# A change to a kernel

A Trainium2 kernel in raw Bass. Each change is traced through the code before it is run; then its result is given, and at the end why.

## The inputs

From the reference program:

~~~python
D_MODEL = 1024
BATCH = 1
SEQ = 256
DEPTH = 1
PLE_DIM = 256
HEAD_DIM = 64
A_Q_HEADS = 8
A_KV_HEADS = 2
A_GROUP = A_Q_HEADS // A_KV_HEADS
A_WINDOW = 128
B_HEADS = 8
B_PATTERNS = ((128, 1), (512, 4), (2048, 16))
N_HEADS_TOTAL = A_Q_HEADS + B_HEADS
A_Q = A_Q_HEADS * HEAD_DIM
A_KV = A_KV_HEADS * HEAD_DIM
B_W = B_HEADS * HEAD_DIM
D_IN = A_Q + 2 * A_KV + 3 * B_W
D_MIX = A_Q + B_W
D_FF = 2816
NUM_BUCKETS = 32
MAX_DISTANCE = 2048
BLOCK = 128
EPS = 1e-6
NEG_INF = -1e30
DEPTH_2 = 2
CTX_LEN = 256
GRID_W = 64
N_HEADS = 8
N_KV_HEADS = 2
KV_GROUP = N_HEADS // N_KV_HEADS
HEAD_DIM_2 = 128
ATTN_WIDTH = N_HEADS * HEAD_DIM_2
KV_WIDTH = N_KV_HEADS * HEAD_DIM_2
ROPE_AXIS_DIM = HEAD_DIM_2 // 2
ROPE_THETA = 10000.0
Q_BLOCK = 128
HYENA_WIDTH = D_MODEL // 2
HYENA_PROJ = 3 * HYENA_WIDTH
SHORT_CONV = 3
FILTER_EMB = 33
FILTER_BANDS = (FILTER_EMB - 1) // 2
FILTER_HIDDEN = 64
FILTER_OUT_GAIN = 0.05
DECAY_TARGET = 1e-2
FAST_DECAY_PCT = 0.3
SLOW_DECAY_PCT = 1.5
def setup_inputs(seed=0):
    out = dict(first_inputs(seed))
    for name, value in second_inputs(seed + 1).items():
        if name != "x":
            out[name + "_2"] = value
    return out
def setup_inputs(seed=0):
    import zlib
    import numpy as np
    out = dict(_drawn_inputs(seed))
    spreads = {}
    factors = {'sinks': 8.0,
     'ffn2_post_g': 3.675,
     'ple_pre_g': 4.846,
     'ctx_2': 3.844,
     'b_mod_2': 4.042,
     'q_norm_2': 8.0,
     'k_norm_2': 8.0,
     'conv_b_2': 8.0,
     'filt_freq_2': 3.848}
    for name, (base, spread) in spreads.items():
        noise = np.random.default_rng([zlib.crc32(name.encode()), seed]).standard_normal(out[name].shape)
        drawn = base * np.exp(spread * noise) if base else spread * noise
        out[name] = jnp.asarray(drawn.astype(out[name].dtype))
    for name, factor in factors.items():
        out[name] = (out[name] * factor).astype(out[name].dtype)
    return out
~~~

## The kernel

This version passes the check below. Parts that the changes do not touch are left out, as marked.

~~~python
from contextlib import ExitStack
import numpy as np
import concourse.bass as bass
from concourse import mybir
F32 = mybir.dt.float32
F32R = mybir.dt.float32r
ALU = mybir.AluOpType
ACT = mybir.ActivationFunctionType
AX = mybir.AxisListType
P = 128
D = 1024
KT = D // P
TX = 256
TB = 2 * TX
DFF = 2816
FT = DFF // P
# ... lines 17 to 39 left out
def shape_tables():
# ... lines 41 to 57 left out
    col = np.tile(np.arange(64, dtype=np.float32), TX // 64)
# ... lines 59 to 90 left out
    at, used = {}, []
# ... lines 92 to 107 left out
FIRST, TOTAL = {}, 0
for _name, _n in STAGES:
    FIRST[_name] = TOTAL
# ... lines 111 to 139 left out
X_SHARED = (3, 5, 7)
# ... lines 141 to 152 stand in the diff
LATER_AT = 4
# ... lines 154 to 177 stand in the diff
    return sum(m not in ROWED for m in range(n_norm + 1))
def roots_done(n_norm, t=0):
    return sum(2 if m in ROWED else 1 for m in range(n_norm)) + 1 + t
def recips_done(n_norm, t=0):
    return sum(2 if m in ROWED or m in ROW_BANK else 1 for m in range(n_norm)) + 1 + t
def split_parts(c):
    return c + 1 + sum(h <= c for h in SPLIT_HALVES)
# ... lines 185 to 190 left out
def steps(eng, stage, body, tail=0, least=3):
    n, c0 = CHUNKS[stage], FIRST[stage]
    head = least + (n - least - tail) % 3
    turns = (n - head - tail) // 3
    if turns < 2 or stage in ("ffn1_dn", "b1_in", "ffn2_dn"):
        head, turns, tail = n, 0, 0
    for j in range(head):
        body(None, j, c0 + j)
    if turns:
        with eng.Fori(0, turns) as i:
            for u in range(3):
                body(i, head + u, c0 + head + u)
    for j in range(n - tail, n):
        body(None, j, c0 + j)
def two_blocks_kernel(nc, d):
    with ExitStack() as ctx:
        sems = {}
        def S(name):
            if name not in sems:
                sems[name] = ctx.enter_context(nc.semaphore(name))
            return sems[name]
        K = 1024
# ... lines 213 to 215 left out
        def at(name, shape, off, dt=F32):
            assert off + 4 * int(np.prod(shape[1:])) <= slab, name
            return nc.alloc_sbuf_tensor_at(name, shape, dt, offset=base + off)
# ... lines 219 to 239 left out
        A = 144 * K
        XS, CS, PST = at("XS", [P, 2, D], A), at("CS", [P, 2, D], A + 8 * K), at("PST", [P, 2, TX], A + 16 * K)
        GS = at("GS", [P, 4, P], A + 18 * K)
        HB1, HB2 = at("HB1", [P, FT, TX], A), at("HB2", [P, FT, TB], A)
        MRAW = [at(f"MRAW{i}", [P, 4, 512], off) for i, off in
                enumerate((A + 24 * K, A + 32 * K, A + 40 * K, 120 * K, 132 * K, 56 * K, 80 * K))]
        MROW = at("MROW", [P, 512], A + 24 * K)
        LRAW = [at(f"LRAW{n}", [P, 4, TX], off * K) for n, off in enumerate((120, 124, 128, 188))]
        LACC = [at(f"LACC{n}", [P, 4, TX], off * K) for n, off in enumerate((132, 136, 140, 176, 180, 184))]
        MROW1 = at("MROW1", [P, 512], 200 * K)
        SQ1, SQ2 = at("SQ1", [P, KT, TX], A), at("SQ2", [P, KT, TB], A)
# ... lines 251 to 297 left out
        PAR = at("PAR", [P, 4, P], 202 * K)
        SEL = PAR[:, 3, 32:71]
# ... lines 300 to 307 left out
        GM = sm("GM", [P, 2, 2, 8, 2])
        HG = sm("HG", [P, 2, 8])
        SC = sm("SC", [P, 4 + 8 * 32])
# ... lines 311 to 315 left out
        PS = ctx.enter_context(nc.psum_tensor("PS", [P, 8, 512], F32))
# ... lines 317 to 376 left out
        def acc(m, n):
            return PS[:, m, :] if n == TB else PS[:, m // 2, m % 2 * TX:m % 2 * TX + TX]
        def acc_ready(eng, stage, inst, m, n):
            banks = KT if n == TB else KT // 2
            b = m if n == TB else m // 2
            if b < banks - 1:
                eng.wait_ge(S("acc"), (0, 3, 6, 13)[inst] + b + 1)
            else:
                eng.wait_ge(S("pe_done"), FIRST[stage] + FT // 2)
# ... lines 386 to 392 left out
        def grouped_half(n_norm, v):
            a = TX if n_norm in COPIED else 64 * v
            return RT[:, a:a + 64]
        def spread_roots(n_norm):
# ... lines 397 to 403 stand in the diff
            for n, (dst, name) in enumerate(((FW[layer][0], "filt_w1_2"), (FW[layer][1], "filt_w2_2"), (FW[layer][2], "filt_w3_2"),
                                             (FW4[layer], "filt_w4_2"))):
                for t in range(2):
                    rows = slice(FH * t, FH * t + (FE if n == 0 else FH))
                    eng.dma_start(dst[rows, :], d[name][layer]).then_inc(S(("filter", "late")[layer]), 16)
            eng.dma_start(HBR[layer][:, :], d["hyena_bias_2"][layer:layer + 1, :]).then_inc(S(("filter", "late")[layer]), 16)
            eng.dma_start(DEC[layer][:, :, :], d["decay"].rearrange("(t p) n -> p t n", p=P))\
               .then_inc(S(("filter", "late")[layer]), 16)
        def dft_table(eng, sem):
            eng.dma_start(DFT[:, :, :], d["dft"].rearrange("(t p) n -> p t n", p=P)).then_inc(S(sem), 16)
        def load_rows(eng, name):
# ... lines 415 to 424 left out
        def _(sp):
            def load(i, c, src, dst, half=lambda ap, t: ap[:, t * (ap.shape[1] // 2):(t + 1) * (ap.shape[1] // 2), :]):
                if c >= RING:
                    sp.wait_ge(S("lo_done"), lin(i, 3, lo_parts(c - RING)))
                if c < HALVED:
                    for part, sem in enumerate((f"raw{c}", f"raw_end{c}")):
                        ks = slice(KT // 2 * part, KT // 2 * part + KT // 2)
                        for t in range(2):
                            sp.dma_start(half(dst(RAW[:, c, :]), t)[:, ks, :], half(src, t)[:, ks, :]).then_inc(S(sem), 16)
                    return
                for t in range(2):
                    sp.dma_start(half(dst(RAW[:, c % RING, :]), t), half(src, t)).then_inc(S(f"raw{c % RING}"), 16)
            def cols(w, n_first, k=KT, width=2 * P):
                return w.rearrange("(k p) n -> p k n", p=P)[:, :, bass.ds(n_first, width)]
# ... lines 439 to 453 stand in the diff
            def later_load(i):
                if i == 0:
                    sp.wait_ge(S("late"), FILTER_LOADS + 48)
                elif i >= LATER_RING:
                    sp.wait_ge(S("mod_acc"), later_steps(i - LATER_RING))
                r, half, k = LATER[i]
                src = d["w_mod_2"][1][P * k:P * k + P, 2048 * r:2048 * r + 2048]
                sp.dma_start(LRAW[i % LATER_RING][:, :, :], src.rearrange("p (b n) -> p b n", b=4)[:, :, TX * half:TX * half + TX])\
                  .then_inc(S(f"mod_raw{i % LATER_RING}"), 16)
# ... lines 463 to 466 left out
            def gate_up(stage, w, layer=None):
                view = w.rearrange("(k p) (t n) -> p k t n", p=P, t=2)
                def body(i, j, c):
                    load(i, c, view[:, :, :, bass.ds(lin(i, 3 * P, j * P), P)],
                         lambda r: r.rearrange("p (k t n) -> p k t n", k=KT, t=2), lambda ap, t: ap[:, :, t, :])
                    if layer == 0 and i is None and j == 2:
                        for name in PAR_AT:
                            if PAR_AT[name][0] == 0 and name != FIRST_GAIN:
                                load_rows(sp, name)
# ... lines 476 to 485 stand in the diff
                if layer is None and stage != "gu0":
                    steps(sp, stage, body)
                else:
                    for j in range(FT):
                        body(None, j, FIRST[stage] + j)
            def down(stage, w):
# ... lines 492 to 499 stand in the diff
                        later_loads(FT + j - 4)
                    if stage == "dn0" and i is None and j == FT // 2 - 2:
                        sp.wait_ge(S("h"), FT * 3)
                        sp.dma_start(HFK[:, :, :], tap_rows).then_inc(S("tables"), 16)
                        sp.dma_start(DFTK[:, :, :], d["dft"].rearrange("(t p) n -> p t n", p=P)[:, :, TX:TB]).then_inc(S("tables"), 16)
                steps(sp, stage, body, tail=2)
# ... lines 506 to 515 stand in the diff
                steps(sp, stage, body)
            def tables(layer):
                if layer == 0:
                    sp.wait_ge(S("xu"), 4 * KT - len(X_SHARED))
                    sp.wait_ge(S("xv"), len(X_SHARED))
                else:
                    sp.wait_ge(S("xd"), 2 * KT)
                sp.wait_ge(S("pe_done"), FIRST[f"win{layer}"])
                for dst, src in ((FOLD[:, :], d["fold"]), (UNFOLD[:, :, :], d["unfold"].rearrange("(t p) n -> p t n", p=P))):
                    sp.dma_start(dst, src).then_inc(S("tables"), 16)
                if layer == 1:
                    flat = KR[:, :, :, :].rearrange("p a b n -> p (a b n)")
                    sp.dma_start(flat, spectrum_rows.rearrange("p a n -> p (a n)")).then_inc(S("tables"), 16)
                sp.dma_start(ROPE[:, :, :], d["rope"]).then_inc(S("tables"), 16)
            x_rows = d["x"][0].rearrange("(t p) n -> p t n", p=P)
            for h, sem in enumerate(("in_x", "in_x_end")):
                sp.dma_start(XS[:, :, 512 * h:512 * h + 512], x_rows[:, :, 512 * h:512 * h + 512]).then_inc(S(sem), 16)
# ... lines 533 to 542 stand in the diff
            load(None, FIRST["ple_proj"], d["w_ple_proj"][0].rearrange("(k p) n -> p k n", p=P), by_k(2))
# ... lines 544 to 576 left out
        def _(pool):
# ... lines 578 to 588 left out
            def add_squares(count, n_norm):
                pool.wait_ge(S("n_sq"), squares_before(n_norm + 1))
                for r, w in enumerate((4, 2, 1)):
                    if r:
                        pool.wait_ge(S("n_pre"), 3 * count + r)
                    pool.tensor_tensor(SQ1[:, 0:w, :], SQ1[:, 0:w, :], SQ1[:, w:2 * w, :], ALU.add).then_inc(S("n_pre"), 1)
            add_squares(0, 0)
            pool.wait_ge(S("ext_ev"), 1)
            pool.dma_start(bias_rows, EXT[:, :]).then_inc(S("bias_out"), 16)
            pool.wait_ge(S("bias_out"), 16)
# ... lines 599 to 604 stand in the diff
                    pool.tensor_tensor(FWS[layer][:, r, :], FW4[layer][:, 0:HW], FW4[layer][:, HW:2 * HW], op).then_inc(S("f_w"), 1)
            def x_update(u, ks=range(KT)):
                for k in ks:
                    pool.wait_ge(S("xt"), KT * (u // 2) + k + 1)
                    pool.tensor_tensor(X[:, k, 0:TX], X[:, k, 0:TX], TU[:, k, :], ALU.add).then_inc(S("xu"), 1)
            def ctx_over_rms(inst):
# ... lines 611 to 616 stand in the diff
                pool.dma_start(KS[64 - 64 * h:128 - 64 * h, :], Z[64 * h:64 * h + 64, 4, :]).then_inc(S("ks"), 16)
# ... lines 618 to 652 left out
        def _(act):
# ... lines 654 to 670 left out
            def context_squares():
                act.wait_ge(S("c_ev"), 4)
# ... lines 673 to 675 left out
            def context_std():
                act.wait_ge(S("n_bcc"), 1)
                act.activation(CROOT, PS[:, 4, 0:64], ACT.Sqrt, scale=1.0 / D, bias=EPSC[:, 0:1]).then_inc(S("n_rtc"), 1)
            def context_his(ks):
                for k in ks:
# ... lines 681 to 690 stand in the diff
                act.activation(HA[layer][:, l, :], FU[layer][:, 1, :], ACT.Sin).then_inc(S("f_h"), 1)
            def down(stage, inst, hb, shi, n):
                def body(i, j, c):
                    if inst < 2 and j == FT // 2 - 1:
                        root_table()
                    split_w(i, c + AHEAD)
                    if i is not None or j + AHEAD < FT // 2:
                        split_h(i, inst, stage, j + AHEAD, hb, shi, n)
                    if inst == 1 and i is None and j == 0:
                        mod_rows()
                    if inst == 1 and j == 1:
                        context_squares()
                    if inst == 1 and j == 4:
                        context_std()
                    if inst == 1 and j in (7, 8):
                        context_his(range(4 * (j - 7), 4 * (j - 7) + 4))
                    if inst == 1 and j in (4, 6, 8):
                        filter_sine(0, j // 2 - 2)
                    if inst == 3 and i is None and j == 2:
                        stream_rows()
                steps(act, stage, body, tail=2)
# ... lines 712 to 733 left out
            def gained(name, ready):
                for k in range(KT):
                    ready(k)
                    act.activation(AHI1[:, k, :], X[:, k, 0:TX], ACT.Identity, scale=par(name, k)).then_inc(S("act_hi"), 1)
                for k in range(0, KT, 4):
                    act.activation(SQ1[:, k:k + 4, :], X[:, k:k + 4, 0:TX], ACT.Square).then_inc(S("n_sq"), 4)
            def silus1(stage, inst, pre):
                def low_part(i, j, c):
                    act.wait_ge(S("pe_done"), lin(i, 3, c + 1))
                    if inst or j >= RING:
                        act.wait_ge(S("h"), lin(i, 3, FT * inst + j - RING + 1))
                    act.activation(GU[:, j % RING, :, :], ringw(j)[:, :, TX:TB], ACT.Copy).then_inc(S("gu_lo"), 1)
                def body(i, j, c):
                    if i is None and j == FT - 1:
                        first_hidden(inst, HB1, SHI1, TX)
                    if i is None and j == 0:
                        split_w(i, c + AHEAD)
                        if inst == 0:
                            stream_squares()
                    if i is not None or j != 1:
                        low_part(i, j, c)
                        if i is not None or j < FT - 1:
                            split_w(i, c + AHEAD + 1)
                    if i is None and j == 0:
                        low_part(i, 1, c + 1)
                        split_w(i, c + AHEAD + 2)
                        norm_std(pre, 2)
                    act.wait_ge(S("gu"), lin(i, 3, FT * inst + j + 1))
                    act.activation(GU[:, j % RING, 0, :], GU[:, j % RING, 0, :], ACT.Silu).then_inc(S("sil"), 1)
                    if inst == 0 and i is None and j == 2:
                        act.wait_ge(S("par_ev"), 3)
                        act.wait_ge(S("const"), 2)
                        for v, name in enumerate(("c_2", "c_ctx_2")):
                            act.activation(SC[:, 4:].rearrange("p (k n) -> p k n", n=32)[:, :, v], par(name, 0, 8), ACT.Silu)\
                               .then_inc(S("sc"), 1)
                    if inst == 0 and i is None and j == 3:
                        act.wait_ge(S("p_ev"), 1)
                        act.activation(PHI[:, :, :], P32[:, :, :], ACT.Copy).then_inc(S("p_hi"), 1)
                steps(act, stage, body, tail=1, least=6)
            act.dma_start(IDENT[:, :], d["ident"]).then_inc(S("in_x"), 16)
            act.dma_start(GS[0:KT, 0, :], d[FIRST_GAIN].rearrange("a n -> (a n)").rearrange("(r n) -> r n", n=P)).then_inc(S("in_x"), 16)
            def x_out(b):
                act.wait_ge(S("act_lo"), 2 * b + 2)
# ... lines 777 to 780 left out
            def first_gained(b):
                act.wait_ge(S("tr_x"), b + 1)
                for t in range(2):
                    act.activation(AHI1[:, 2 * b + t, :], PS[:, b, t * TX:t * TX + TX], ACT.Identity, scale=par(FIRST_GAIN, 2 * b + t))\
# ... lines 785 to 805 left out
            for inst, (pre, post) in enumerate(((0, 1), (4, 5))):
# ... lines 807 to 831 left out
                steps(act, "b1_in", project)
# ... lines 833 to 862 left out
                mixed_hi(1)
# ... lines 864 to 870 stand in the diff
                        split_w(None, FIRST["b1_out"] + j + AHEAD)
# ... lines 872 to 926 left out
            def ctx_modulated(inst, which, shift, ks=range(KT)):
                for k in ks:
                    act.wait_ge(S("xrc"), KT * inst + k + 1)
                    act.activation(SQ2[:, k, TX:TB], SQ2[:, k, TX:TB], ACT.Identity,
                                   scale=GM[:, layer, which, k, 1:2], bias=mod_tile(shift, k, 1)).then_inc(S("xmc"), 1)
# ... lines 932 to 937 left out
            for layer in range(2):
# ... lines 939 to 953 left out
                def hyena_tiles(q, m0):
                    if layer == 0 and m0 < HT:
                        act.wait_ge(S("y_tr"), 2)
                    for t in range(2):
                        m = m0 + t
                        act.activation(HY[:, m, 0:nt], win_out(layer, q)[:, t, :], ACT.Identity,
                                       scale=par("conv_w_2", 36 * layer + 12 + m), bias=par("conv_b_2", 12 * layer + m))\
# ... lines 961 to 1001 left out
                def exps(u):
# ... lines 1003 to 1005 left out
                    for t in range(2):
                        src = PS[:, 2 * s + t, :] if grp == 0 else PS[:, 2 * s, TX * t:TX * t + TX]
                        n = TB if grp == 0 else TX
                        col = h * tq + 2 * grp + t
# ... lines 1010 to 1149 left out
                            act.wait_ge(S("mod_acc"), later_steps(len(LATER) - 1))
# ... lines 1151 to 1189 left out
        def _(dve):
# ... lines 1191 to 1234 left out
            def later_sums(j):
                for i in range(3 * (j - LATER_AT), 3 * (j - LATER_AT) + 3):
                    if not 0 <= i < len(LATER):
                        continue
# ... lines 1239 to 1245 stand in the diff
                            dve.tensor_scalar(LACC[a][:, :, :], raw, col, None, ALU.mult).then_inc(S("mod_acc"), 1)
                            continue
                        dve.wait_ge(S("mod_acc"), later_steps(i - 2) - len(later_accs(i - 2)) + v + 1)
                        dve.scalar_tensor_tensor(out=LACC[a][:, :, :], in0=raw, scalar=col, in1=LACC[a][:, :, :],
                                                 op0=ALU.mult, op1=ALU.add).then_inc(S("mod_acc"), 1)
            def gain_columns(layer, w):
                first, name = ((8, "norm_mix_2"), (32, "norm_ffn_2"))[w]
                dve.scalar_tensor_tensor(out=GM[:, layer, w, :, :], in0=MOD[:, layer, first:first + 8, :], scalar=1.0,
                                         in1=over_tokens(par(name, 8 * layer, 8), 2), op0=ALU.add, op1=ALU.mult)
# ... lines 1255 to 1287 left out
            def down(stage, inst, hb, shi, slo, n):
                def body(i, j, c):
                    if inst != 2 or i is not None or j < FT // 2 - 1:
                        split_w(i, c + AHEAD)
                    if i is not None or j + AHEAD < FT // 2:
                        split_h(i, inst, j + AHEAD, hb, shi, slo, n)
                    if inst == 1 and j in (3, 5, 7):
                        network(0, j // 2 - 1)
                    if inst == 1 and j >= 9:
                        decay(0, j - 9)
                    if inst == 1 and i is None and j == 2:
                        mod_columns()
                    if inst == 1 and j == 4:
                        dve.wait_ge(S("mod_ev"), MAIN // 4)
                        gain_columns(0, 0)
                        gain_columns(0, 1)
                        dve.wait_ge(S("n_rtc"), 1)
                        dve.reciprocal(CROOT, CROOT).then_inc(S("n_rt2"), 1)
                    if inst == 1 and j in (6, 7):
                        context_scaled(range(4 * (j - 6), 4 * (j - 6) + 4))
                    if inst == 1 and j in (8, 9):
                        context_los(range(4 * (j - 8), 4 * (j - 8) + 4))
# ... lines 1310 to 1474 left out
                steps(dve, "b1_in", z_tiles)
# ... lines 1476 to 1603 left out
            for layer in range(2):
# ... lines 1605 to 1633 left out
                def tapped(q, m0):
                    n = HY_TURN[layer][q]
                    dve.wait_ge(S("hy_mid"), 12 * layer + 2 * n + 2)
                    for t in range(2):
                        m, turn = m0 + t, 24 * layer + 4 * n + 2 * t
# ... lines 1639 to 1705 left out
                def maxima(u):
# ... lines 1707 to 1712 left out
                    col = h * tq + 2 * grp
# ... lines 1714 to 1884 left out
                def unnormed(j):
# ... lines 1886 to 1892 left out
                    dve.scalar_tensor_tensor(out=HB2[:, j, 0:TX], in0=SIL[:, j, TX:TB], scalar=STD[:, 17 + 2 * j:18 + 2 * j],
# ... lines 1894 to 1903 stand in the diff
                        return
                    split_w(i, c + AHEAD)
                    if layer == 1:
                        dve.wait_ge(S("gu_lo"), lin(i, 3, 2 * FT + j + 1 - UNNORMED))
                        both = SIL[:, j % RING, :].rearrange("p (t n) -> p t n", t=2)
                        dve.tensor_tensor(both, ringw(j)[:, :, 0:TX], both, ALU.add).then_inc(S("gu_sum"), 1)
# ... lines 1910 to 1953 left out
        def _(pe):
# ... lines 1955 to 2088 left out
            def down(stage, inst, shi, slo):
                def body(i, j, c):
                    chunk_ready(i, c)
                    pe.wait_ge(S("hs_lo"), lin(i, 3, FT // 2 * inst + j + 1))
                    end = i is None and j == FT // 2 - 1
                    begin = i is None and j == 0
                    for m in (2, 3, 6, 4, 5, 7, 0, 1) if begin else range(KT):
                        if begin and m in (0, 2, 4):
                            pe.wait_ge(S("h"), FT * (inst + 1) - (0, 0, 2, 0, 1)[m])
                        if begin and m == 7:
                            pe.wait_ge(S("mod_ev"), 12)
                        for kk in range(2):
                            last = product(acc(m, TB), *weights(c, m, kk, D), shi[:, j % RING, kk, 0:TB],
                                           slo[:, j % RING, kk, 0:TB], begin and kk == 0, end and kk == 1, shared=True)
                        if end:
                            last.then_inc(S("acc" if m < KT - 1 else "pe_done"), 1)
                    if not end:
# ... lines 2106 to 2113 stand in the diff
                    if j == 3:
# ... lines 2115 to 2136 left out
            def down_rows(stage, inst, shi, slo):
# ... lines 2138 to 2147 left out
                def body(i, j, c):
                    two = inst == 3
                    if two and i is None and j == FT // 2 - 2:
                        return
                    end = i is None and j == FT // 2 - 1
                    if two and end:
                        chunk_ready(None, c - 1)
                        pe.wait_ge(S("hs_lo"), FT // 2 * inst + j)
                    chunk_ready(i, c)
                    pe.wait_ge(S("hs_lo"), lin(i, 3, FT // 2 * inst + j + 1))
                    for t in range(2):
                        if two and i is None and j == 0 and t == 1:
                            pe.wait_ge(S("h"), FT * 4 - 2)
                        for f in range(2):
                            if two and end:
                                row_product(j - 1, c - 1, t, f, False, False)
                            last = row_product(j, c, t, f, i is None and j == 0, end)
                            if end and (two or (t, f) != (1, 1)):
                                last.then_inc(S("acc"), 1)
                    if not (two and end):
                        last.then_inc(S("pe_done"), 1)
                    among_downs(inst, i, j)
                steps(pe, stage, body, tail=2)
            def spare(bank, count):
                for _ in range(count):
                    pe.matmul(PS[:, bank, 0:TX], IDENT[:, :], ONES[:, :].unsqueeze(1).broadcast_to([P, 2, P]), start=True, stop=True)
            def mod_turn(turn=1, bank=5, rows=MROW):
                pe.wait_ge(S("mod_row"), turn)
                for q in range(4):
                    last = pe.transpose(PS[:, bank, q * P:q * P + P], rows[:, q * P:q * P + P], IDENT[:, :])
                last.then_inc(S("mod_tr"), 1)
            def later_rows(part):
                last_load = 16 * part + 15
                pe.wait_ge(S("mod_acc"), later_steps(last_load))
                for i in (last_load - 1, last_load):
                    r, half, _ = LATER[i]
                    for v, a in enumerate(later_accs(i)):
                        x = 2 * r + v
                        for b in range(4):
# ... lines 2187 to 2192 stand in the diff
                    at = 4 + 32 * k - 2 * r
# ... lines 2194 to 2200 stand in the diff
                for k in range(KT):
# ... lines 2202 to 2205 left out
            def context_rows():
                pe.wait_ge(S("n_rt2"), 3)
                pe.wait_ge(S("mod_ev"), MAIN // 4)
# ... lines 2209 to 2280 left out
            for inst, (pre, post) in enumerate(((0, 1), (4, 5))):
                f = f"ffn{inst + 1}"
                def gate_up(i, j, c):
# ... lines 2284 to 2294 left out
                    if inst == 0 and 2 <= j < 8:
                        if j == 2:
                            later_parameters()
                        elif j == 3:
# ... lines 2299 to 2308 stand in the diff
                down_rows(f + "_dn", inst, SHI1, SLO1)
# ... lines 2310 to 2318 stand in the diff
                    out = ringz(j)
                    by_columns(i, c, [out[:, 0, :], out[:, 1, :]], AHI1, ALO1, TX,
                               ready=wait_k("act_lo", KT) if i is None and j == 0 else None, next_out=ringz(1)[:, 0, :],
                               behind=BEHIND if j == 0 else (), begun=len(BEHIND) if j == 1 else 0)
# ... lines 2323 to 2329 stand in the diff
                        pe.wait_ge(S("a_sb"), 8 * (g if g == 3 else 1))
                    elif g == 0:
# ... lines 2332 to 2350 left out
                def keys_first(g):
# ... lines 2352 to 2357 left out
                    for hl in range(4):
                        for a, src in enumerate((SB0[g][:, hl, :], SB1[g][:, hl, 0:P], SB1[g][:, hl, P:TX])):
                            bank, col = (3 * hl + a) // 4 + 3, (3 * hl + a) % 4 * P
                            last = pe.transpose(PS[:, bank, col:col + P], src, IDENT[:, :])
                    last.then_inc(S("a_tr"), 1)
                def mixed(g):
# ... lines 2364 to 2367 left out
                    elif g >= 2:
# ... lines 2369 to 2376 left out
                    last.then_inc(S("a_pv"), 1)
# ... lines 2378 to 2405 stand in the diff
                        pe.wait_ge(S("f_ev"), j - RING + 1)
# ... lines 2407 to 2417 stand in the diff
# ... lines 2418 to 2474 left out
            for layer in range(2):
# ... lines 2476 to 2511 left out
                def query_sums(pair):
                    pe.wait_ge(S("h_sq"), 5 * layer + pair + 2)
                    for h in (2 * pair, 2 * pair + 1):
                        for t in range(tq):
# ... lines 2516 to 2519 left out
                            else:
                                col = TX + (h - 6) * tq + t
# ... lines 2522 to 2797 left out
~~~

## The check

Each version is built for the chip and then run in the instruction-level simulator with its race detector on. The run must end, and the outputs must be finite and agree with the reference within bounds. A version can fail by a data race, a semaphore race, a deadlock, NaN or inf, wrong values, a read of memory that it has not written, or a refusal by the build. The simulator fills memory that was never written with NaN and refuses most reads of bytes that still belong to an earlier tile.

## Change 1, to the kernel above

~~~diff
--- before.py
+++ after.py
@@ -141,12 +141,11 @@
 GROUPS = (2, 1)
 S_BANK = ((6, 7, 4, 3), (4, 5, 1, 3))
 MAIN = MODC
-GU_MODS = 2
+POOLED = 8
 HALVED = 2
 SPLIT_HALVES = (0, 1, 2, FIRST["b1_in"] + 1, FIRST["ple_gate"])
-DN_MODS = 1
-DN_LOADS = (0, 1, 2, 7)
-FILLED = GU_MODS + DN_MODS
+AT_ATTENTION = POOLED + 1
+AT_BORDER = AT_ATTENTION + 10
 BEHIND = (1, 3, 5)
 BEHIND_WIN = (0, 2, 4, 6)
 LATER = [(w % 2, ph, w // 2) for ph in range(2) for w in range(16)] + [(2, w % 2, w // 2) for w in range(16)]
@@ -154,24 +153,27 @@
 LATER_RING = 4
 SUMMED = (11, 15, 20)
 def mod_slot(t):
-    if t < FILLED + 6:
-        return t % 3
-    if t < GU_MODS + 17:
-        return 3 + (t - FILLED - 6) % 4
-    return t - GU_MODS - 17 if t < GU_MODS + 22 else (t - GU_MODS - 22) % 3
+    if t < AT_ATTENTION:
+        return 2
+    if t < AT_BORDER:
+        return 3 + (t - AT_ATTENTION) % 4
+    return t - AT_BORDER
+def mod_used_by(t):
+    return 2 + t - POOLED
 def later_turn(i):
-    return sum(mod_slot(t) == i % LATER_RING for t in range(MAIN)) + i // LATER_RING + 1
+    return mod_turns(MAIN - 1, i % LATER_RING) + i // LATER_RING + 1
 def later_accs(i):
     r, half, _ = LATER[i]
     if i >= 32:
         return (half,)
     return (3 * half, 3 * half + 1) if r == 0 else (3 * half + 2,)
 def later_steps(i):
-    return sum(len(later_accs(n)) for n in range(i + 1))
-def mod_turns(t):
-    return sum(mod_slot(u) == mod_slot(t) for u in range(t + 1))
+    return 4 * POOLED + sum(len(later_accs(n)) for n in range(i + 1))
+def mod_turns(t, slot=None):
+    slot = mod_slot(t) if slot is None else slot
+    return (POOLED if slot < 2 else 0) + sum(mod_slot(u) == slot for u in range(POOLED, t + 1))
 def mod_before(t):
-    return max((u for u in range(t) if mod_slot(u) == mod_slot(t)), default=None)
+    return max((u for u in range(POOLED, t) if mod_slot(u) == mod_slot(t)), default=None)
 def squares_before(n_norm):
     return sum(4 if m in ROWED else KT for m in range(n_norm))
 def sums_done(n_norm):
@@ -397,7 +399,7 @@
             return RT[:, 0:TX] if n_norm in COPIED else RT[:, TX:TB]
         def filter_tables(eng, layer):
             if layer == 0:
-                eng.wait_ge(S("mod_used"), MAIN)
+                eng.wait_ge(S("mod_used"), mod_used_by(MAIN - 1))
             else:
                 eng.wait_ge(S("pe_done"), FIRST["mix0"])
             eng.dma_start(ZF[layer][:, :], d["zfeat"]).then_inc(S(("filter", "late")[layer]), 16)
@@ -439,15 +441,17 @@
             def by_k(k):
                 return lambda r: r.rearrange("p (k n) -> p k n", k=k)
             def mod_load(t):
-                if mod_slot(t) >= 5 and mod_turns(t) == 1:
+                if t == POOLED:
+                    sp.wait_ge(S("mod_used"), 1)
+                elif mod_slot(t) >= 5 and mod_turns(t) == 1:
                     sp.wait_ge(S("pe_done"), FIRST["b1_out"])
                 elif mod_slot(t) >= 3 and mod_turns(t) == 1:
                     sp.wait_ge(S("pe_done"), FIRST["b1_in"])
                     sp.wait_ge(S("bias_out"), 16)
-                elif t == GU_MODS + 17:
+                elif t == AT_BORDER:
                     sp.wait_ge(S("a_pv"), 4)
                 if mod_before(t) is not None:
-                    sp.wait_ge(S("mod_used"), mod_before(t) + 1)
+                    sp.wait_ge(S("mod_used"), mod_used_by(mod_before(t)))
                 r, k = t // 8, t % 8
                 src = d["w_mod_2"][0][P * k:P * k + P, 2048 * r:2048 * r + 2048]
                 sp.dma_start(MRAW[mod_slot(t)][:, :, :], src.rearrange("p (b n) -> p b n", b=4)).then_inc(S(f"mod_raw{mod_slot(t)}"), 16)
@@ -476,10 +480,8 @@
                     if layer == 0 and i is None and j == 4:
                         sp.dma_start(PST[:, :, :], d["p"][0, 0].rearrange("(t p) n -> p t n", p=P)).then_inc(S("in_rows"), 16)
                         sp.dma_start(CS[:, :, :], d["ctx_2"][0].rearrange("(t p) n -> p t n", p=P)).then_inc(S("in_rows"), 16)
-                    if layer == 0 and 6 <= j < GU_MODS + 6:
-                        mod_load(j - 6)
                     if layer == 1 and j == 0:
-                        for t in range(GU_MODS + 17, GU_MODS + 22):
+                        for t in range(AT_BORDER, MAIN):
                             mod_load(t)
                     if stage == "gu0":
                         later_loads(j - 4)
@@ -492,8 +494,6 @@
                 view = w.rearrange("(k p) n -> p k n", p=P)
                 def body(i, j, c):
                     load(i, c, view[:, bass.ds(lin(i, 6, 2 * j), 2), :], by_k(2))
-                    if stage == "ffn1_dn" and j in DN_LOADS:
-                        mod_load(GU_MODS + DN_LOADS.index(j))
                     if stage == "ffn2_dn" and j == 0:
                         filter_tables(sp, 0)
                     if stage == "dn0" and i is None and j < 2:
@@ -506,10 +506,10 @@
             def plain(stage, w, first=0):
                 def body(i, j, c):
                     load(i, c, cols(w, lin(i, 6 * P, first + 2 * P * j)), by_k(KT))
-                    if stage == "b1_in" and i is None and j == 1:
-                        mod_load(FILLED + 3)
+                    if stage == "b1_in" and i is None and j == 3:
+                        mod_load(POOLED)
                     if stage == "b1_out" and j < 2:
-                        mod_load(FILLED + 6 + j)
+                        mod_load(AT_ATTENTION + j)
                     if stage == "ple_gate" and j == 2:
                         sp.wait_ge(S("pe_done"), FIRST["ple_proj"])
                         dft_table(sp, "dft")
@@ -533,10 +533,8 @@
             gate_up("ffn1_gu", d["ffn1_w_gu"][0], 0)
             down("ffn1_dn", d["ffn1_w_down"][0])
             plain("b1_in", d["w_in"][0])
-            for t in range(FILLED + 4, FILLED + 6):
-                mod_load(t)
             plain("b1_out", d["w_out"][0])
-            for t in range(FILLED + 8, GU_MODS + 17):
+            for t in range(AT_ATTENTION + 2, AT_BORDER):
                 mod_load(t)
             gate_up("ffn2_gu", d["ffn2_w_gu"][0], 1)
             down("ffn2_dn", d["ffn2_w_down"][0])
@@ -599,6 +597,29 @@
             for b in range(2):
                 src = bass.AP(tensor=bias_rows.tensor, offset=8 * b * 384, ap=[[1, P], [384, 8], [1, TX]])
                 pool.dma_start(BIAS[b][:, :, :], src).then_inc(S("bias_out"), 16)
+            def pooled_load(n):
+                k, half = n // 2, n % 2
+                src = d["w_mod_2"][0][P * k:P * k + P, 2 * TB * half:2 * TB * half + 2 * TB]
+                pool.dma_start(MRAW[2][:, 2 * half:2 * half + 2, :], src.rearrange("p (b n) -> p b n", b=2)).then_inc(S(f"mod_raw{half}"), 16)
+            def pooled_sums():
+                pool.wait_ge(S("sc"), 2)
+                for n in range(2):
+                    pooled_load(n)
+                for n in range(2 * POOLED):
+                    k, half = n // 2, n % 2
+                    pool.wait_ge(S(f"mod_raw{half}"), 16 * (k + 1))
+                    for v in range(2):
+                        raw, acc = (MRAW[a][:, 2 * half:2 * half + 2, :] for a in (2, v))
+                        col = SC[:, 4 + 32 * k + v:4 + 32 * k + v + 1]
+                        if k == 0:
+                            pool.tensor_scalar(acc, raw, col, None, ALU.mult).then_inc(S("mod_acc"), 1)
+                            continue
+                        pool.wait_ge(S("mod_acc"), 2 * (n - 2) + v + 1)
+                        pool.scalar_tensor_tensor(out=acc, in0=raw, scalar=col, in1=acc, op0=ALU.mult, op1=ALU.add)\
+                            .then_inc(S("mod_acc"), 1)
+                    if n + 2 < 2 * POOLED:
+                        pool.wait_ge(S("mod_acc"), 2 * n + 2)
+                        pooled_load(n + 2)
             def tap_weights(layer):
                 pool.wait_ge(S(("filter", "late")[layer]), FILTER_LOADS)
                 for r, op in enumerate((ALU.add, ALU.subtract)):
@@ -611,6 +632,7 @@
                 pool.wait_ge(S("n_rtc"), inst + 1)
                 for k in range(KT):
                     pool.tensor_tensor(SQ2[:, k, TX:TB], X[:, k, TX:TB], RT[:, TX:TB], ALU.mult).then_inc(S("xrc"), 1)
+            pooled_sums()
             add_squares(1, 2)
             pool.wait_ge(S("zt"), 6)
             for h in range(2):
@@ -681,10 +703,10 @@
                     act.wait_ge(S("xrc"), k + 1)
                     act.activation(AHI2[:, k, 1, :], CX[:, k, :], ACT.Identity, bias=MOD[:, 0, k, 1:2]).then_inc(S("ctx_hi"), 1)
             def mod_rows():
-                act.wait_ge(S("mod_used"), MAIN)
+                act.wait_ge(S("mod_used"), mod_used_by(MAIN - 1))
                 act.activation(MROW[:, :], PS[:, 7, :], ACT.Copy).then_inc(S("mod_row"), 1)
             def later_rows():
-                act.wait_ge(S("mod_used"), MAIN + 3)
+                act.wait_ge(S("mod_used"), mod_used_by(MAIN - 1) + 3)
                 act.activation(MROW1[:, :], PS[:, 6, :], ACT.Copy).then_inc(S("mod_row"), 1)
             def filter_sine(layer, l):
                 act.wait_ge(S("f_arg"), 7 * (3 * layer + l + 1))
@@ -864,7 +886,7 @@
                 keys_out(3)
                 mixed_hi(2)
                 mixed_hi(3)
-                act.wait_ge(S("mod_used"), GU_MODS + 17)
+                act.wait_ge(S("mod_used"), mod_used_by(AT_BORDER - 1))
                 root_table()
                 for part in range(2):
                     for j in (range(3), range(3, 4))[part]:
@@ -1239,7 +1261,7 @@
                     k = LATER[i][2]
                     dve.wait_ge(S(f"mod_raw{i % LATER_RING}"), 16 * later_turn(i))
                     if i == 32:
-                        dve.wait_ge(S("mod_used"), MAIN + 1)
+                        dve.wait_ge(S("mod_used"), mod_used_by(MAIN - 1) + 1)
                     for v, a in enumerate(later_accs(i)):
                         raw, col = LRAW[i % LATER_RING][:, :, :], SC[:, 4 + 32 * k + v:4 + 32 * k + v + 1]
                         if k == 0:
@@ -1894,10 +1916,10 @@
                                              in1=SIL[:, j, 0:TX], op0=ALU.add, op1=ALU.mult).then_inc(S("h"), 1)
                 def hidden2(i, j, c):
                     if layer == 0 and j == 16:
-                        dve.wait_ge(S("mod_used"), MAIN + 2)
+                        dve.wait_ge(S("mod_used"), mod_used_by(MAIN - 1) + 2)
                     if i is None and j == FT - 1:
                         if layer == 0:
-                            dve.wait_ge(S("mod_used"), MAIN + 3)
+                            dve.wait_ge(S("mod_used"), mod_used_by(MAIN - 1) + 3)
                         first_hidden(inst, HB2, SHI2, SLO2, nt)
                     if layer == 1 and i is None and j < UNNORMED:
                         unnormed(j)
@@ -2106,8 +2128,6 @@
                         last.then_inc(S("pe_done"), 1)
                 steps(pe, stage, body, tail=2)
             def among_downs(inst, i, j):
-                if inst == 0 and 3 <= j < DN_MODS + 3:
-                    modulation(GU_MODS + j - 3)
                 if inst == 1:
                     if j == 1:
                         mod_turn()
@@ -2187,6 +2207,14 @@
                             last = pe.matmul(PS[32 * b:32 * b + 32, 6, TX * half:TX * half + TX], SEL[:, 7 - x:39 - x], LACC[a][:, b, :],
                                              start=part == 0 and x == 0, stop=r == 2, skip_group_check=True)
                 last.then_inc(S("mod_used"), 1)
+            def pooled_rows():
+                pe.wait_ge(S("c_ev"), 4)
+                pe.wait_ge(S("mod_acc"), 4 * POOLED)
+                for v in range(2):
+                    for b in range(4):
+                        last = pe.matmul(PS[32 * b:32 * b + 32, 7, :], SEL[:, 7 - v:39 - v], MRAW[v][:, b, :], start=v == 0, stop=False,
+                                         skip_group_check=True)
+                last.then_inc(S("mod_used"), 1)
             def modulation(*ts):
                 for t in ts:
                     r, k = t // 8, t % 8
@@ -2194,7 +2222,7 @@
                     pe.wait_ge(S(f"mod_raw{mod_slot(t)}"), 16 * mod_turns(t))
                     for b in range(4):
                         last = pe.matmul(PS[32 * b:32 * b + 32, 7, :], SC[:, at:at + 32], MRAW[mod_slot(t)][:, b, :],
-                                         start=t == 0, stop=t == MAIN - 1)
+                                         start=False, stop=t == MAIN - 1, skip_group_check=True)
                     last.then_inc(S("mod_used"), 1)
             def context_sums():
                 pe.wait_ge(S("xmc"), KT)
@@ -2299,10 +2327,6 @@
                             embedding_rows()
                         elif j in (5, 7):
                             context(j // 2 - 2)
-                    if inst == 0 and j == GU_MODS + 8:
-                        pe.wait_ge(S("sc"), 2)
-                        pe.wait_ge(S("c_ev"), 4)
-                        modulation(*range(GU_MODS))
                 for j in range(FT):
                     gate_up(None, j, FIRST[f + "_gu"] + j)
                 pe.wait_ge(S("gu_sum"), FT * (inst + 1) - 1)
@@ -2310,9 +2334,8 @@
                 rows_turned(inst, 0)
                 if inst == 1:
                     break
-                modulation(FILLED)
+                pooled_rows()
                 rows_turned(inst, 1)
-                modulation(FILLED + 1, FILLED + 2)
                 def project(i, j, c):
                     if j >= 6:
                         pe.wait_ge(S("zt"), 2 * (j - 6) + 1)
@@ -2323,7 +2346,7 @@
                     if j == 2:
                         norm_sum_added(1, 2)
                 steps(pe, "b1_in", project)
-                modulation(*range(FILLED + 3, FILLED + 6))
+                modulation(POOLED)
                 def scores(g):
                     bank = SCORE_BANK[g]
                     if g >= 2:
@@ -2378,28 +2401,28 @@
                 pe.wait_ge(S("ks"), 32)
                 scores(0)
                 scores(1)
-                modulation(FILLED + 6)
+                modulation(AT_ATTENTION + 0)
                 scores(2)
-                modulation(FILLED + 7)
+                modulation(AT_ATTENTION + 1)
                 pe.wait_ge(S("a_sb"), 16)
                 for b in range(3):
                     for a in range(4 * b, min(4 * b + 4, 10)):
                         tile = 5 if a < 2 else 13 + a // 2
                         last = pe.transpose(PS[:, 3 + b, a % 4 * P:a % 4 * P + P], Z[:, tile, a % 2 * P:a % 2 * P + P], IDENT[:, :])
                     last.then_inc(S("vt_tr"), 1)
-                modulation(FILLED + 8, FILLED + 9)
+                modulation(AT_ATTENTION + 2, AT_ATTENTION + 3)
                 scores(3)
-                modulation(FILLED + 10)
+                modulation(AT_ATTENTION + 4)
                 keys_first(0)
-                modulation(FILLED + 11, FILLED + 12)
+                modulation(AT_ATTENTION + 5, AT_ATTENTION + 6)
                 keys_first(1)
                 mixed(0)
-                modulation(FILLED + 13)
+                modulation(AT_ATTENTION + 7)
                 keys_first(2)
                 mixed(1)
                 keys_first(3)
                 mixed(2)
-                modulation(FILLED + 14, FILLED + 15)
+                modulation(AT_ATTENTION + 8, AT_ATTENTION + 9)
                 mixed(3)
                 for j in range(4):
                     if j >= RING:
@@ -2407,11 +2430,11 @@
                     out = ring1(j)
                     by_columns(None, FIRST["b1_out"] + j, [out[:, 0, :], out[:, 1, :]], AHI1, ALO1, TX,
                                ready=wait_k("act_lo", 2 * KT) if j == 0 else None)
-                modulation(GU_MODS + 17)
+                modulation(AT_BORDER)
                 norm_sums(3, 2, SQ1)
-                modulation(GU_MODS + 18)
+                modulation(AT_BORDER + 1)
                 norm_rows(3)
-                modulation(*range(GU_MODS + 19, GU_MODS + 22))
+                modulation(*range(AT_BORDER + 2, MAIN))
             pe.wait_ge(S("p_lo"), 1)
             pe.wait_ge(S("gu"), 2 * FT)
             pe.wait_ge(S("mod_ev"), MAIN // 4)
~~~

### Trace

1. The diff, in order.
 - Constants: `GU_MODS`, `DN_MODS`, `FILLED` go; `POOLED = 8`, `AT_ATTENTION = 9`, `AT_BORDER = 19` come.
 - `mod_slot`, `mod_turns`, `mod_before`, `later_turn`, `later_steps` are recounted; `mod_used_by` is new.
 - `filter_tables`, ACT's `mod_rows` and `later_rows`, and DVE's `later_sums` and `hidden2`: new `mod_used` thresholds.
 - SP: loads 0 to 7 go; load 8 moves to `b1_in` j = 3.
 - Pool: `pooled_load` and `pooled_sums` on MRAW[0..2], `mod_raw0`, `mod_raw1`, `mod_acc`.
 - PE: `pooled_rows` into bank 7; `modulation` loses `start` and gains `skip_group_check`; the early calls go.

2. Numbering. The old border range `range(GU_MODS + 17, GU_MODS + 22)` is 19 to 23, and `t // 8` must cover the 6144 columns in three pieces, so MAIN = 24. The new slots are: t = 8 in 2; t = 9..18 in 3,4,5,6,3,4,5,6,3,4; t = 19..23 in 0..4. The old formula gave the same slots from 8 on. The PE calls cover 8; then 9; 10; 11,12; 13; 14,15; 16; 17,18; then 19; 20; 21..23. Each t occurs once.

3. `mod_used`. `pooled_rows` gives 1 and each later `modulation` one more, so t = 8 gives 2, t = 18 gives 12, t = 23 gives 17. `mod_used_by(t)` = t − 6 returns 2, 12 and 17. The old waits on MAIN become 17, those on MAIN + 1..3 become 18..20, and the border wait on 19 becomes 12. All agree.

4. `mod_raw` counts. Pool issues eight loads per half, taking `mod_raw0` and `mod_raw1` to 128 each. `mod_turns(19)` is 8 + 1 = 9, hence 144, which SP's load 19 reaches. Slot 2 has no pool increments under its own name: `mod_turns(8)` = 1 and `mod_turns(21)` = 2. For slot 3, t = 22 is turn 4 (9, 13, 17, 22). `later_turn(0)` = 9 + 0 + 1 = 10 and `later_turn(3)` = 4 + 0 + 1 = 5. These match the order of issue.

5. Pool's loop by hand. n = 0: wait `mod_raw0` 16, two `tensor_scalar` writes to halves 0 of MRAW[0] and MRAW[1], `mod_acc` 2. Then wait 2 and load n = 2 over half 0 of MRAW[2]. n = 1 does the same for half 1, with `mod_acc` 4. n = 2, v = 0: wait `mod_raw0` 32 and `mod_acc` ≥ 1, the op that wrote this accumulator; v = 1 waits 2. n = 15: k = 7, wait `mod_raw1` 128, v = 1 waits 2·13 + 2 = 28, which is op number 27 counted from 0, the write at n = 13, v = 1. The final count is 32 = 4·POOLED.
 Could a raw half be overwritten early? The load waits for `2 * n + 2`, which is both readers of n. Could one semaphore carry two DMAs in flight, against which the Trainium skill's DMA page warns? The load for n + 2 is issued only after load n was consumed, and each half has its own semaphore. That closes it.

6. Operands. The source columns are 1024·half, width 1024, viewed as two blocks of 512; the destination is `[P, 2, 512]`. The two halves give blocks 0..3, as the old 2048-wide load did for r = 0. The scalars `SC[:, 4 + 32k + v]` are those `later_sums` takes. Pool reads and writes only SBUF here, so the PSUM page's ban on GpSimd is not touched. The scalar-tensor form on Pool is named by no rule against it in the Trainium skill, and the shapes are plain fp32. The local name `acc` hides the helper only inside `pooled_sums`.

7. `pooled_rows`. `SEL[:, 7 - v:39 - v]` is 32 wide, M = 32 at quadrant b. `later_rows` uses the same window to put sum x in row x, so v = 0 and 1 fill rows 0 and 1, where the old r = 0 passes put them. The Trainium skill's PSUM page says `first_mm` clears the bits of one bank × the quadrants written: v = 0 clears quadrant b and writes all 512 columns, v = 1 adds. `modulation` from t = 8 with `start=False` then adds everywhere. Rows 2 to 5 start at zero from SEL's zero columns. The group stays open across other matmuls, but the old one also lived in bank 7 from gate-up to the border, so the others keep out of that bank; `c_ev` ≥ 4 is retained.

8. Waits lost with the removed block. PE no longer waits `sc` 2 itself. Could it read SC unordered in `modulation(8)`? PE waits `mod_acc` 32; Pool's first op follows `pool.wait_ge(S("sc"), 2)`; ACT wrote SC after `const` 2. The chain holds. SEL's writer is in left-out lines; the printed lines do not show it later than this first use.

9. Reuse of MRAW. SP's load 8 overwrites slot 2: it waits `mod_used` ≥ 1, after PE's wait on 32, thus after Pool's last read. Load 19 overwrites MRAW[0], last read by `pooled_rows`; the wait on `a_pv` 4 is for later PE matmuls, and the Trainium skill's TensorE page has matmuls complete in program order. Load 20 follows on the same SP queue. Load 21 waits `mod_used` 2.
 Before the change, slots 0 to 2 (A + 24K to A + 48K) were filled from j = 6 of gate-up; now from `sc` 2, after j = 2. XS, CS, PST and GS end at A + 20K and HB1 at A + 22K, so the printed neighbours do not overlap. SQ1 ends at A + 8K.

10. Deadlock. Pool stands in `pooled_sums` before `add_squares(1, 2)`. It needs only `sc`, set by ACT at j = 2 of gate-up, and its own DMAs; nothing printed in ffn1 needs Pool's later work. SP at `b1_in` j = 3 waits for `mod_used` 1, with all `ffn1_dn` chunks already issued, so PE can reach `pooled_rows`. `b1_in` runs unrolled (2304/256 = 9 chunks), so `i is None and j == 3` occurs exactly once. PE needs load 8 only after the whole of `b1_in`, and SP sends chunk 4 once PE passes `pooled_rows`. No cycle.

11. `mod_acc` is shared by Pool and later DVE. `later_steps` begins at 32, so DVE's first count is 33. Could DVE increment before Pool ends? The later loads follow the border loads, behind `a_pv` and `mod_used`, which follow PE's wait on 32. The increments are ordered.

12. Weighing. The counts, slots and orderings agree everywhere they are printed. The riskiest new access is `pooled_rows` reading MRAW[0] and MRAW[1] written by Pool, closed by `pe.wait_ge(S("mod_acc"), 4 * POOLED)`. The remaining doubt is the left-out early users of A + 24K and the writer of SEL. The forecast is a pass.

Verdict before the run: it passes the check (chance of passing: 80 in 100).

### Result

The version was refused by the build.

~~~text
ValueError: I-1185: Engine Pool is invalid for TensorScalarPtr instruction. Must be DVE. A scalar_tensor_tensor runs only on the Vector engine (DVE), and the compiler refuses the program. Use nc.vector.scalar_tensor_tensor
  line 2818, in kernel: two_blocks_kernel(nc, aps)
  line 574, in two_blocks_kernel: @block.gpsimd
  line 635, in _: pooled_sums()
  line 618, in pooled_sums: pool.scalar_tensor_tensor(out=acc, in0=raw, scalar=col, in1=acc, op0=ALU.mult, op1=ALU.add)\
~~~

## Trying a fix

The message says that `scalar_tensor_tensor` runs only on the Vector engine. `pooled_sums`, added by the change, issues it on `pool` as soon as k reaches 1 (n = 2); the two k = 0 rounds use `tensor_scalar`, which the build let through. No other printed Pool line uses the refused form. A repair that keeps the sums on Pool can form the product and the add as two Pool instructions, with 4 KiB for the product. No free space is printed for certain, so MRAW[2] serves: blocks 0 and 1 hold the raw half, blocks 2 and 3 the product. Loads must then go singly, each after the last multiply has read the raw half. Two k = 0 rounds give 2 increments each and fourteen others 4 each, so `mod_acc` ends at 60, not 32; `later_steps` and `pooled_rows` must follow.

~~~diff
--- before.py
+++ after.py
@@ -143,4 +143,5 @@
 MAIN = MODC
 POOLED = 8
+POOL_STEPS = 4 + 8 * (POOLED - 1)
 HALVED = 2
 SPLIT_HALVES = (0, 1, 2, FIRST["b1_in"] + 1, FIRST["ple_gate"])
@@ -169,5 +170,5 @@
     return (3 * half, 3 * half + 1) if r == 0 else (3 * half + 2,)
 def later_steps(i):
-    return 4 * POOLED + sum(len(later_accs(n)) for n in range(i + 1))
+    return POOL_STEPS + sum(len(later_accs(n)) for n in range(i + 1))
 def mod_turns(t, slot=None):
     slot = mod_slot(t) if slot is None else slot
@@ -601,24 +602,25 @@
                 k, half = n // 2, n % 2
                 src = d["w_mod_2"][0][P * k:P * k + P, 2 * TB * half:2 * TB * half + 2 * TB]
-                pool.dma_start(MRAW[2][:, 2 * half:2 * half + 2, :], src.rearrange("p (b n) -> p b n", b=2)).then_inc(S(f"mod_raw{half}"), 16)
+                pool.dma_start(MRAW[2][:, 0:2, :], src.rearrange("p (b n) -> p b n", b=2)).then_inc(S(f"mod_raw{half}"), 16)
             def pooled_sums():
                 pool.wait_ge(S("sc"), 2)
-                for n in range(2):
-                    pooled_load(n)
+                pooled_load(0)
+                raw, prod = MRAW[2][:, 0:2, :], MRAW[2][:, 2:4, :]
+                done = 0
                 for n in range(2 * POOLED):
                     k, half = n // 2, n % 2
                     pool.wait_ge(S(f"mod_raw{half}"), 16 * (k + 1))
                     for v in range(2):
-                        raw, acc = (MRAW[a][:, 2 * half:2 * half + 2, :] for a in (2, v))
+                        acc = MRAW[v][:, 2 * half:2 * half + 2, :]
                         col = SC[:, 4 + 32 * k + v:4 + 32 * k + v + 1]
-                        if k == 0:
-                            pool.tensor_scalar(acc, raw, col, None, ALU.mult).then_inc(S("mod_acc"), 1)
-                            continue
-                        pool.wait_ge(S("mod_acc"), 2 * (n - 2) + v + 1)
-                        pool.scalar_tensor_tensor(out=acc, in0=raw, scalar=col, in1=acc, op0=ALU.mult, op1=ALU.add)\
-                            .then_inc(S("mod_acc"), 1)
-                    if n + 2 < 2 * POOLED:
-                        pool.wait_ge(S("mod_acc"), 2 * n + 2)
-                        pooled_load(n + 2)
+                        pool.tensor_scalar(prod if k else acc, raw, col, None, ALU.mult).then_inc(S("mod_acc"), 1)
+                        done += 1
+                        pool.wait_ge(S("mod_acc"), done)
+                        if v == 1 and n + 1 < 2 * POOLED:
+                            pooled_load(n + 1)
+                        if k:
+                            pool.tensor_tensor(acc, acc, prod, ALU.add).then_inc(S("mod_acc"), 1)
+                            done += 1
+                            pool.wait_ge(S("mod_acc"), done)
             def tap_weights(layer):
                 pool.wait_ge(S(("filter", "late")[layer]), FILTER_LOADS)
@@ -2210,5 +2212,5 @@
             def pooled_rows():
                 pe.wait_ge(S("c_ev"), 4)
-                pe.wait_ge(S("mod_acc"), 4 * POOLED)
+                pe.wait_ge(S("mod_acc"), POOL_STEPS)
                 for v in range(2):
                     for b in range(4):
~~~

Both Pool forms left are ones that the build has already accepted, and each dependent operation waits for its predecessor. Each half's semaphore still reaches 128, and the final count of 60 is shared by PE and DVE. The product stays inside MRAW[2], so no new bytes are taken. What remains is what the refusal hid: the left-out writer of SEL, now read earlier by PE, and left-out users of the MRAW range during gate-up. A pass is more likely than not. Chance of passing: 72 in 100.

The patched version stopped with an error in the simulator.

~~~text
RuntimeError: Attempt to update semaphore #119 mod_raw0 but it's being used by a software dma
~~~

### A second try, on top of the first

The run shows that the first fault is gone: the build accepts the two Pool instructions, and a second fault that the refusal hid now shows. The message says that `mod_raw0` is in use by a software DMA when something else updates it. `pooled_load` raises `mod_raw0` and `mod_raw1` with DMAs from Pool, while SP's `mod_load` for t = 19 and 20 and `later_load` raise them from the hardware path; the stop is likely at t = 19. The change's sharing of both names is at fault. Pool's loads need a semaphore raised by Pool alone, and `bias_out` already is one in the printed lines. Its three loads end at 48; after a wait for 48 the pooled loads count on, to 48 + 16·(n + 1), and existing waits stay safe. `mod_turns` must drop POOLED: `mod_turns(19)` becomes 1 and `later_turn(0)` 2.

~~~diff
--- before.py
+++ after.py
@@ -173,5 +173,5 @@
 def mod_turns(t, slot=None):
     slot = mod_slot(t) if slot is None else slot
-    return (POOLED if slot < 2 else 0) + sum(mod_slot(u) == slot for u in range(POOLED, t + 1))
+    return sum(mod_slot(u) == slot for u in range(POOLED, t + 1))
 def mod_before(t):
     return max((u for u in range(POOLED, t) if mod_slot(u) == mod_slot(t)), default=None)
@@ -602,7 +602,8 @@
                 k, half = n // 2, n % 2
                 src = d["w_mod_2"][0][P * k:P * k + P, 2 * TB * half:2 * TB * half + 2 * TB]
-                pool.dma_start(MRAW[2][:, 0:2, :], src.rearrange("p (b n) -> p b n", b=2)).then_inc(S(f"mod_raw{half}"), 16)
+                pool.dma_start(MRAW[2][:, 0:2, :], src.rearrange("p (b n) -> p b n", b=2)).then_inc(S("bias_out"), 16)
             def pooled_sums():
                 pool.wait_ge(S("sc"), 2)
+                pool.wait_ge(S("bias_out"), 48)
                 pooled_load(0)
                 raw, prod = MRAW[2][:, 0:2, :], MRAW[2][:, 2:4, :]
@@ -610,5 +611,5 @@
                 for n in range(2 * POOLED):
                     k, half = n // 2, n % 2
-                    pool.wait_ge(S(f"mod_raw{half}"), 16 * (k + 1))
+                    pool.wait_ge(S("bias_out"), 48 + 16 * (n + 1))
                     for v in range(2):
                         acc = MRAW[v][:, 2 * half:2 * half + 2, :]
~~~

No semaphore is added. The first pooled load follows the full 48 of the bias loads, so any wait for 16 or 48 has its counted increments ordered before the new ones. Each pooled load follows the wait for the one before; the last brings the count to 304. `mod_raw0` and `mod_raw1` carry only SP's loads. Risks left are an unprinted increment of `bias_out`, the writer of SEL and unprinted users of the MRAW range. A pass is likely. Chance of passing: 77 in 100.

The patched version passed the check.

The run confirms both repairs together in the simulator; the patched version was not run on a chip. The patch cures the fault for the check, and Pool still forms the sums. It gives up the second raw half in flight: a load now overlaps only the previous half's last add. The wait between the two k = 0 multiplies orders more than needed. Of the three earlier DMAs on `bias_out`, which the second try calls loads, one is the store of `EXT` and two are loads. Both tries rest on left-out lines: the writer of SEL, other users of the MRAW range and any other increment of `bias_out`. The pass shows no fault there in the simulator, but the printed lines do not prove it.

## Why change 1 failed

Two rules decide the case. The first is the build's own: a `scalar_tensor_tensor` is accepted only on DVE. Before the change Pool's printed arithmetic was plain `tensor_tensor`, so these lines never met it. The `tensor_scalar` on Pool was accepted, as the later runs show.

The second rule is the simulator's: a semaphore that a software DMA raises may not also be updated from another path with no reset between. The Trainium skill's DMA page makes a DMA issued from Pool software-generated and one issued from SP hardware-generated. Before the change SP alone, in the printed lines, raised `mod_raw0` and `mod_raw1`, while `bias_out` and `ks` were raised by Pool. `pooled_load` mixed the two kinds under the same names, although the counts added up.

On a chip. The build refuses this version, so no program exists and nothing reaches a chip.

The trace in hindsight. Step 6 went wrong. It looked for a rule against the scalar-tensor form on Pool, found none and took that as leave to run it there. Shapes and memories were checked, but the engine was not shown to accept the instruction.

The printed code gave a warning, though not a proof. Every other printed `scalar_tensor_tensor` is issued on `dve`: in `later_sums`, `gain_columns` and `unnormed`, whose call ends on the line before `hidden2`. Pool's printed arithmetic before the change is `tensor_tensor` only, in `add_squares`, `tap_weights`, `x_update` and `ctx_over_rms`.

Steps 4 and 5 missed the second fault. Their counts are right: Pool's loads take `mod_raw0` to 128 and SP's load 19 would take it to 144. They asked how far each semaphore counts and whether two loads share it in flight, not whether Pool's and SP's DMAs may share it at all. The patched version keeps `mod_raw0` and `mod_raw1` for SP.

Steps 2 and 3 recount correctly. Step 12 ranked a read of MRAW as the riskiest access and so missed both the new engine for an old operation and the new issuer for old semaphores.

To carry over. When a change moves arithmetic or loads to another engine, check each instruction kind against what that engine accepts before counting semaphores. A `scalar_tensor_tensor` is accepted only on DVE, while `tensor_scalar` and `tensor_tensor` are also built on Pool. Then check who else raises each DMA semaphore: a semaphore that a DMA issued from Pool raises may not also be raised by a DMA issued from SP with no reset between, even when the counts fit.
